# A change to a kernel

A Trainium2 kernel in raw Bass. Each change is traced through the code before it is run; then its result is given, and at the end why.

## The inputs

From the reference program:

~~~python
D_MODEL = 1024
BATCH = 1
SEQ = 256
DEPTH = 2
GRID_W = 64
CTX_LEN = 256
MLA_HEADS = 8
QK_NOPE = 64
QK_ROPE = 32
V_DIM = 64
Q_LORA = 256
KV_LORA = 128
Q_BLOCK = 128
ROPE_BASE = 10000.0
ATTN_SCALE = (QK_NOPE + QK_ROPE) ** -0.5
ATTN_W = MLA_HEADS * V_DIM
POOL_WINDOWS = (2, 4, 8, 16)
POOL_GROUPS = 4
POOL_W = D_MODEL // 2
POOL_GC = POOL_W // POOL_GROUPS
IN_W = Q_LORA + KV_LORA + QK_ROPE + POOL_W
IN_SPLITS = (Q_LORA, Q_LORA + KV_LORA, Q_LORA + KV_LORA + QK_ROPE)
MIX_W = ATTN_W + POOL_W
FNET_GROUPS = 4
FNET_GC = D_MODEL // FNET_GROUPS
D_FF_DENSE = 2816
N_EXPERTS = 8
TOP_K = 2
D_FF_EXPERT = 3584
N_EVEN = (DEPTH + 1) // 2
N_ODD = DEPTH // 2
EPS = 1e-6
kernel_name = "hybrid_mla_pool_fnet_moe_prefix_dit"
_drawn_inputs = setup_inputs
def setup_inputs(seed: int = 0) -> dict:
    key = jax.random.key(seed)
    ks = iter(jax.random.split(key, 32))
    D = D_MODEL
    HQ = MLA_HEADS * (QK_NOPE + QK_ROPE)
    HKV = MLA_HEADS * (QK_NOPE + V_DIM)
    def nrm(shape, scale):
        return jax.random.normal(next(ks), shape, jnp.float32) * scale
    return {
        "x": nrm((BATCH, SEQ, D), 1.0),
        "c": nrm((BATCH, D), 1.0),
        "ctx": nrm((BATCH, CTX_LEN, D), 1.0),
        "c_ctx": nrm((D,), 1.0),
        "ada_w": nrm((DEPTH, D, 6 * D), 0.5 * D ** -0.5),
        "ada_b": nrm((DEPTH, 6 * D), 0.02),
        "norm_mix_g": 1.0 + nrm((DEPTH, D), 0.02),
        "norm_ffn_g": 1.0 + nrm((DEPTH, D), 0.02),
        "mix_in_w": nrm((N_EVEN, D, IN_W), D ** -0.5),
        "cq_norm_g": 1.0 + nrm((N_EVEN, Q_LORA), 0.02),
        "ckv_norm_g": 1.0 + nrm((N_EVEN, KV_LORA), 0.02),
        "w_uq": nrm((N_EVEN, Q_LORA, HQ), Q_LORA ** -0.5),
        "w_ukv": nrm((N_EVEN, KV_LORA, HKV), KV_LORA ** -0.5),
        "pool_w": nrm((N_EVEN, POOL_GROUPS, POOL_GC, POOL_GC), POOL_GC ** -0.5),
        "pool_scale": 1.0 + nrm((N_EVEN, POOL_W), 0.02),
        "mix_out_w": nrm((N_EVEN, MIX_W, D), MIX_W ** -0.5),
        "ffn_w1": nrm((N_EVEN, D, D_FF_DENSE), D ** -0.5),
        "ffn_w3": nrm((N_EVEN, D, D_FF_DENSE), D ** -0.5),
        "ffn_w2": nrm((N_EVEN, D_FF_DENSE, D), D_FF_DENSE ** -0.5),
        "fnet_out_w": nrm((N_ODD, D, D), D ** -0.5),
        "router_w": nrm((N_ODD, D, N_EXPERTS), D ** -0.5),
        "moe_w1": nrm((N_ODD, N_EXPERTS, D, D_FF_EXPERT), D ** -0.5),
        "moe_w3": nrm((N_ODD, N_EXPERTS, D, D_FF_EXPERT), D ** -0.5),
        "moe_w2": nrm((N_ODD, N_EXPERTS, D_FF_EXPERT, D), D_FF_EXPERT ** -0.5),
        "final_g": 1.0 + nrm((D,), 0.02),
    }
def setup_inputs(seed=0):
    import zlib
    import numpy as np
    out = dict(_drawn_inputs(seed))
    spreads = {}
    factors = {'ctx': 4.238,
     'norm_mix_g': 6.921,
     'norm_ffn_g': 4.216,
     'cq_norm_g': 8.0,
     'ckv_norm_g': 8.0,
     'pool_scale': 6.458,
     'final_g': 2.851}
    for name, (base, spread) in spreads.items():
        noise = np.random.default_rng([zlib.crc32(name.encode()), seed]).standard_normal(out[name].shape)
        drawn = base * np.exp(spread * noise) if base else spread * noise
        out[name] = __import__('jax').numpy.asarray(drawn.astype(out[name].dtype))
    for name, factor in factors.items():
        out[name] = (out[name] * factor).astype(out[name].dtype)
    return out
~~~

## The kernel

This version passes the check below. Parts that the changes do not touch are left out, as marked.

~~~python
import math
from contextlib import ExitStack
import numpy as np
import concourse.bass as bass
from concourse import mybir
F32 = mybir.dt.float32
F32R = mybir.dt.float32r
I32 = mybir.dt.int32
ALU = mybir.AluOpType
ACT = mybir.ActivationFunctionType
AX_X = mybir.AxisListType.X
P = 128
D = 1024
KD = D // P
T = 256
TC = 256
TA = T + TC
GRID_W = 64
HEADS, NOPE, ROPE, VD = 8, 64, 32, 64
QK = NOPE + ROPE
Q_LORA, KV_LORA = 256, 128
WINDOWS = (2, 4, 8, 16)
NG = 4
GC = D // NG
HALF_GC = GC // 2 + 1
F_DENSE, F_EXPERT, EXPERTS = 2816, 3584, 8
# ... lines 27 to 30 left out
SCALE = float(QK) ** -0.5
EPS = 1e-6
CAP = 96
QUAD = 32
TRIPLES = CAP // QUAD
GROUP = 4
MAX_ROUNDS = -(-T // CAP)
# ... lines 38 to 40 left out
PIECE = 2048
RING = 14 * PIECE
FOURS = 4
STEPS = 12
# ... lines 45 to 48 left out
SPLITS_DENSE = 2
MIXER_BUFFERS = {"mixin": 3, "mixout": 4, "fnet": 3}
PRODUCTS = ((0, 0), (0, 1), (1, 0))
PAD = 8
PADDED = T + 2 * PAD
# ... lines 54 to 57 left out
    VEC[_name] = (_at, _at + _n)
    _at += _n
VECS = _at
# ... lines 61 to 67 stand in the diff
def dense_pieces():
    order = []
    for g in range(GROUPS):
        order += [("w1", g), ("w3", g)] + ([("w2", g - 1)] if g else [])
    return order + [("w2", GROUPS - 1)]
def expert_pieces():
    order = []
    for pair in range(3):
# ... lines 76 to 97 left out
def constants():
    con = np.zeros((P, CONS), np.float32)
    def put(name, a):
        con[:a.shape[0], CON[name][0]:CON[name][1]] = a
    put("ident", np.eye(P))
    put("mean", np.full((P, P), 1.0 / D))
    put("before", np.triu(np.ones((P, P)), 1))
    rot = np.zeros((QK, QK))
    half = ROPE // 4
    for b in (NOPE, NOPE + ROPE // 2):
        for j in range(half):
            rot[b + half + j, b + j] = -1.0
            rot[b + j, b + half + j] = 1.0
    put("rot", rot)
# ... lines 112 to 117 stand in the diff
    for e in range(EXPERTS):
        fold[e::QUAD, e] = 1.0
    put("fold", fold)
# ... lines 121 to 129 left out
    edge = np.ones((NG, 2, PAD))
    for g, w in enumerate(WINDOWS):
        count = np.clip(t - w // 2 + w, 0, T) - np.clip(t - w // 2, 0, T)
        edge[g] = w / np.stack([count[:PAD], count[-PAD:]])
    put("edge", np.tile(edge.reshape(1, -1), (P, 1)))
    c = np.arange(GC)
    a = 2.0 * np.pi * ((c[:, None] * c[None, :]) % GC) / GC
    half = np.concatenate([np.cos(a)[:, 0:HALF_GC], np.sin(a)[:, 0:HALF_GC]], axis=1)
# ... lines 138 to 145 left out
def build(nc, vec_d, con_d, rope_d, x_d, ctx_d, ada_d, mixa_d, mixb_d, attn_d, mixout_d, ffn_d,
          dft_d, fnet_d, router_d, moe_d, out_d):
    ctx = ExitStack()
    with ctx:
        def sb(name, cols, dt=F32):
            return ctx.enter_context(nc.sbuf_tensor(name, [P, cols], dt))
        def sem(name):
            return ctx.enter_context(nc.semaphore(name))
# ... lines 154 to 156 left out
        tail = nc.alloc_sbuf_tensor_at("tail", [P, 2816], F32, offset=ring_at + 4 * (RING + 11520))
# ... lines 158 to 161 left out
        ada = sb("ada", 2 * 96)
        moda = sb("moda", 5 * KD)
        rstd = sb("rstd", TA)
# ... lines 165 to 173 left out
        bank = [ctx.enter_context(nc.psum_tensor(f"bank{b}", [P, 512], F32)) for b in range(8)]
        def view(t, at, *dims):
            n = int(np.prod(dims))
            v = t[:, at:at + n]
            if len(dims) == 2:
                return v.rearrange("p (a b) -> p a b", a=dims[0])
            if len(dims) == 3:
                return v.rearrange("p (a b c) -> p a b c", a=dims[0], b=dims[1])
            return v
        def C(name):
            return con[:, CON[name][0]:CON[name][1]]
# ... lines 185 to 208 left out
        square_l = view(ring, scratch, KD, T)
# ... lines 210 to 214 left out
        w_ukv = view(work, 1536, 2, HEADS * VD)
        rope = view(work, 2560, 2, T)
# ... lines 217 to 223 stand in the diff
        logits_e = moe[:, 0:T]
        hiddenT = [view(moe, (n + 1) * TRIPLES * 2 * P, TRIPLES, 2 * P) for n in range(2)]
        assert TABLE == 32 and NG * PADDED == 1088
        slot_gate = small[:, 26:28]
        token_root = small[:, 240:242]
# ... lines 229 to 241 left out
        y_parts = [view(split, 4 * PIECE + n * D, D) for n in range(2)]
        spread = view(split, 4 * PIECE + 2 * D, 2, T)
        pick_group = view(split, 4 * PIECE + 2 * D + 2 * T, 2, GROUP * CAP)
        h_tok = [view(split, 2 * PIECE + n * 2 * D, 2, D) for n in range(2)]
        def plain(ap):
            return ap.bitcast(F32)
# ... lines 248 to 259 left out
        squared, mean_ready, root_ready = sem("squared"), sem("mean_ready"), sem("root_ready")
# ... lines 261 to 277 left out
        proj_ready, residual = sem("proj_ready"), sem("residual")
# ... lines 279 to 284 left out
        four_ready, four_high, four_low = sem("four_ready"), sem("four_high"), sem("four_low")
        logits_ready, logits_taken, logits_turned = sem("logits_ready"), sem("logits_taken"), sem("logits_turned")
# ... lines 287 to 297 stand in the diff
        sum_ready, sum_taken = sem("sum_ready"), sem("sum_taken")
        dve_step, pool_step = sem("dve_step"), sem("pool_step")
        out_ready, stored = sem("out_ready"), sem("stored")
        units, first_unit = [], {}
        def add(name, src, cols):
# ... lines 303 to 373 left out
        RUN_OF = {(part, u): n for n, (part, us, _, _) in enumerate(RUNS) for u in us}
        PREP = [("kr", 0)] + [("q", p) for p in range(4)] + [(kind, p) for p in range(4) for kind in ("rot", "k")] \
            + [("v", p) for p in range(4)]
        PREP_BY = ["act" if kind in ("q", "k", "v") else "dve" for kind, _ in PREP]
        NPREP = 6
# ... lines 379 to 384 stand in the diff
        ADA_TAKES = {2: 1.5, 8: 2, 10: 2.5}
        block = ctx.enter_context(nc.Block())
        @block.sync
        def _(sp):
# ... lines 389 to 422 left out
            sp.dma_start(view(ring, scratch + 13376, NG * P), attn_d[:, 2560:]).then_inc(pool_in, 16)
# ... lines 424 to 473 left out
            def link(ins):
                n_step[0] += 1
                ins.then_inc(pool_step, 1)
                pool.wait_ge(pool_step, n_step[0])
# ... lines 478 to 501 left out
        def _(act):
# ... lines 503 to 516 left out
            def per_token(b):
                return bank[b][:, 0:2 * P].rearrange("p (a b) -> p a b", a=2)[:, :, 0]
            def root(stage, source, out):
                act.wait_ge(mean_ready, stage + 1)
                nc.scalar.activation(out, source, ACT.Sqrt, bias=C("eps")).then_inc(root_ready, 1)
# ... lines 522 to 563 left out
            nc.scalar.activation(rstd[:, 0:T], bank[0][:, 0:T], ACT.Sqrt, bias=C("eps"),
                                 scale=float(D) / Q_LORA).then_inc(lora_root, 1)
            nc.scalar.activation(lora_sq[:, 1, :], bank[1][:, :], ACT.Sqrt, bias=C("eps"),
                                 scale=float(D) / KV_LORA).then_inc(lora_root, 1)
            for n, (kind, p) in enumerate(PREP):
# ... lines 569 to 572 left out
                if kind == "q":
                    nc.scalar.activation(queries[0:QK, 2 * p:2 * p + 2, :],
                                         b[0:QK, :].rearrange("p (a b) -> p a b", a=2), ACT.Copy).then_inc(prep_act, 1)
                elif kind == "k":
                    nc.scalar.activation(keys[0:NOPE, 2 * p, :], b[0:NOPE, :], ACT.Copy)
                    nc.scalar.activation(keys[0:NOPE, 2 * p + 1, :], b[NOPE:P, :], ACT.Copy).then_inc(prep_act, 1)
                else:
                    if p == 0:
                        act.wait_ge(pooled, NG)
                    nc.scalar.activation(values[:, p, :], b[:, :], ACT.Copy).then_inc(prep_act, 1)
                if (kind, p) == ("q", 3):
                    act.wait_ge(kr_roped, 1)
                    for hd in range(HEADS):
                        nc.scalar.activation(keys[NOPE:QK, hd, :], krT[NOPE:QK, :], ACT.Copy).then_inc(kr_spread, 1)
            act.wait_ge(pooled, NG)
            def turn_probs(n):
# ... lines 589 to 592 left out
                nc.scalar.activation(probsT[hd % 4][:, :, q * P:(q + 1) * P],
                                     bank[3 + n % 2][:, :].rearrange("p (a b) -> p a b", a=4), ACT.Copy).then_inc(probsT_taken, 1)
            for n in range(len(ITEMS)):
# ... lines 596 to 600 left out
                nc.scalar.activation(probs[:, n % 4, :], bank[n % 3][:, :], ACT.Exp, bias=small[:, 32 + n:33 + n],
                                     scale=SCALE, accum_out=small[:, 48 + n:49 + n]).then_inc(exp_ready, 1)
# ... lines 603 to 605 left out
            for g in range(NG):
                act.wait_ge(pool_ready, g // 2 + 1)
                nc.scalar.activation(mixed[0][:, NG + g, :], bank[3 + g // 2][:, (g % 2) * T:(g % 2) * T + T], ACT.Copy,
                                     scale=V("pool_scale")[:, g:g + 1]).then_inc(pool_high, 1)
            mixer_highs("mixout", MIXER_BUFFERS["mixout"])
            unit_wait(act, first_unit["ffn0"])
            act.wait_ge(mixer_used, first_piece["mixout"] + 5)
            nc.scalar.activation(high_d[:, 0, :], piece_view(0), ACT.Copy).then_inc(high_ready, 1)
            def squares(need):
                for k in range(KD):
                    act.wait_ge(residual, need + k + 1)
                    nc.scalar.activation(square_l[:, k, :], x[:, k, :], ACT.Square).then_inc(squared, 1)
            nc.scalar.activation(small[:, 242:243], C("eps"), ACT.Sqrt)
            squares(0)
            root(1, per_token(6), token_root)
            act.wait_ge(token_ready, 1)
            nc.scalar.activation(small[:, 243:244], C("eps"), ACT.Silu)
# ... lines 623 to 626 left out
            for q in range(1, len(DENSE)):
# ... lines 628 to 631 left out
                nc.scalar.activation(high_d[:, q % SPLITS_DENSE, :], piece_view(q), ACT.Copy).then_inc(high_ready, 1)
                done = q - SPLITS_DENSE
# ... lines 634 to 639 left out
                if done >= 0 and DENSE[done][0] == "w3":
# ... lines 641 to 644 left out
                    nc.scalar.activation(hidden_parts[g % 2][:, 0], hidden_tmp, ACT.Copy).then_inc(hidden_high, 1)
# ... lines 646 to 652 left out
            nc.scalar.activation(rows_parts[0][:, :, :, T:T + 1], dft_rows[:, :, :, 0:1], ACT.Copy).then_inc(rows_high, 1)
            for f in range(8):
# ... lines 655 to 657 left out
                nc.scalar.activation(into[:, :, P:GC], halves[:, :, 1:HALF_GC][:, :, ::-1], ACT.Copy).then_inc(spec_high, 1)
            mixer_highs("fnet", 0, 2)
            for f in range(4):
                act.wait_ge(four_ready, f + 1)
                nc.scalar.activation(fourier[0][:, 2 * f:2 * f + 2, :],
                                     bank[ROW_BANKS[f]][:, :].rearrange("p (a b) -> p a b", a=2), ACT.Copy).then_inc(four_high, 1)
# ... lines 664 to 668 left out
            def take_tok(n):
                f = TOK_ORDER[n]
                act.wait_ge(tok_ready, n + 1)
                nc.scalar.activation(h_tok[0][:, f // 2, (f % 2) * 512:(f % 2) * 512 + 512], bank[TOK_BANKS[f]][:, :], ACT.Copy).then_inc(tok_taken, 1)
            act.wait_ge(logits_ready, 1)
            nc.scalar.activation(logits_e, bank[4][:, 0:T], ACT.Copy).then_inc(logits_taken, 1)
# ... lines 675 to 678 left out
            def take_gathered(group):
                for k in range(0, KD, 2):
                    act.wait_ge(gathered, KD * group + (k + 1))
                    nc.scalar.activation(x_group[:, k, :], bank[5 + k % 3][:, 0:GROUP * CAP], ACT.Copy).then_inc(x_first, 1)
# ... lines 683 to 690 stand in the diff
                for g in range(TRIPLES):
                    if not (first and phase == 0):
                        act.wait_ge(e_turned, PHASES * TRIPLES * i + TRIPLES * (phase - 1) + g + 1)
                    nc.scalar.activation(gate_e[:, g, 0:n], bank[g][:, 0:n], ACT.Silu).then_inc(e_gate, 1)
            def expert(i, first):
                gates(i, 0, first)
# ... lines 697 to 705 stand in the diff
            for j in range(GROUP):
                expert(j, j == 0)
            act.wait_ge(loops_ready, 1)
            groups = act.value_load(loops[0:1, 0:1], min_val=EXPERTS // GROUP, max_val=EXPERTS // GROUP * MAX_ROUNDS)
            with nc.Fori(1, groups, engines=bass.OrderedEngineSet([act.engine]), hint_back_edge=True) as group:
# ... lines 711 to 720 stand in the diff
            def link(ins):
                n_step[0] += 1
                ins.then_inc(dve_step, 1)
                dve.wait_ge(dve_step, n_step[0])
            def rest(source, parts):
                return nc.vector.tensor_tensor(parts[1], source, plain(parts[0]), ALU.subtract)
            def mixer_lows(name, lo=0, hi=None):
                for m in range(first_piece[name] + lo, first_piece[name] + (len(MIXER[name]) if hi is None else hi)):
                    dve.wait_ge(mixer_high, m + 1)
                    nc.vector.tensor_tensor(mixer_part(m, 1), mixer_source(m), plain(mixer_part(m, 0)),
                                            ALU.subtract).then_inc(mixer_low, 1)
                    u = mixer_pieces[m][0]
                    if m + 1 == len(mixer_pieces) or mixer_pieces[m + 1][0] != u:
                        dve.wait_ge(mixer_low, m + 1)
                        dve.sem_inc(unit_free[unit_slot(u)], 1)
            def modulation(slot, name, lo, layer, part, who=0):
                at = 96 * layer + 2 * KD * part + who
                scale = ada[:, at:at + 2 * KD - who].rearrange("p (a b) -> p a b", b=2)[:, :, 0] if who == 0 else \
# ... lines 739 to 747 left out
            def take_ada(run):
# ... lines 749 to 752 left out
                for who in range(2):
                    out = ada[:, at:at + n].rearrange("p (a b) -> p a b", b=2)[:, :, who]
                    ins = nc.vector.tensor_tensor(out, turned[:, :, who], V("ada_b")[:, at // 2:(at + n) // 2], ALU.add)
                ins.then_inc(ada_taken, 1)
                dve.wait_ge(ada_taken, run + 1)
            def reciprocal(stage):
                dve.wait_ge(root_ready, stage + 1)
                nc.vector.reciprocal(token_root, token_root).then_inc(token_ready, 1)
                dve.wait_ge(rstd_spread, stage)
            def scale(source, target, slot, b):
# ... lines 763 to 770 left out
            def add_half(h):
# ... lines 772 to 775 left out
                total = ada_sum[:, u % 2, :]
                for k in range(4):
                    weight = cond[:, 4 * (h % 2) + k, 0:1]
                    if h % 2 == 0 and k == 0:
                        ins = nc.vector.tensor_scalar(total, half_view(h)[:, k, :], weight, None, ALU.mult)
                    else:
                        ins = nc.vector.scalar_tensor_tensor(out=total, in0=half_view(h)[:, k, :], scalar=weight, in1=total,
# ... lines 783 to 872 left out
            for n, (kind, p) in enumerate(PREP):
# ... lines 874 to 877 left out
                if kind == "kr":
                    ins = roped(lambda c: krT[NOPE:QK, 0:T], b, rope_tmp, 1)
# ... lines 880 to 999 left out
            nc.vector.tensor_scalar(mask_all, mask, float(D), None, ALU.mult).then_inc(mask_ready, 1)
            nc.vector.tensor_tensor(cols(64, 2), top2[:, :, 0], top1[:, :, 0], ALU.subtract).then_inc(gap_ready, 1)
# ... lines 1002 to 1011 left out
            def gates():
# ... lines 1013 to 1023 left out
                for r in range(1, MAX_ROUNDS):
                    link(nc.vector.tensor_scalar(cols(200 + r, 1), full, CAP * r + 0.5, None, ALU.is_gt))
                link(nc.vector.tensor_reduce(cols(210, 1), more, AX_X, ALU.add))
                link(nc.vector.tensor_scalar(cols(211, 1), cols(210, 1), float(EXPERTS // GROUP), float(EXPERTS // GROUP),
                                             ALU.mult, ALU.add))
                link(nc.vector.tensor_scalar(cols(212, 1), cols(210, 1), 1.0, None, ALU.add))
                link(nc.vector.tensor_scalar(cols(213, 1), cols(210, 1), float(STEPS * EXPERTS), float(STEPS * EXPERTS - FOURS),
# ... lines 1031 to 1042 stand in the diff
                    ins = nc.vector.tensor_tensor(pick_group[:, t, :].rearrange("p (a b) -> p a b", a=GROUP),
                                                  C("slot_of")[:, P:P + CAP].unsqueeze(1).to_broadcast(spots),
                                                  rank_at[:, t, bass.ds(GROUP * group, GROUP)].unsqueeze(2).to_broadcast(spots),
                                                  ALU.is_equal)
                ins.then_inc(group_picked, 1)
            def token_low(n):
                f = TOK_ORDER[n]
                dve.wait_ge(tok_taken, n + 1)
                half = slice((f % 2) * 512, (f % 2) * 512 + 512)
                nc.vector.tensor_tensor(h_tok[1][:, f // 2, half], bank[TOK_BANKS[f]][:, :], plain(h_tok[0][:, f // 2, half]),
                                        ALU.subtract).then_inc(tok_low, 1)
            def take_gathered(group):
                for k in range(1, KD, 2):
                    dve.wait_ge(gathered, KD * group + (k + 1))
                    nc.vector.tensor_copy(x_group[:, k, :], bank[5 + k % 3][:, 0:GROUP * CAP]).then_inc(x_second, 1)
            def take_y(done):
# ... lines 1059 to 1077 stand in the diff
                for g in range(TRIPLES):
                    dve.wait_ge(e_gate, before + (g + 1))
                    nc.vector.tensor_tensor(gate_e[:, g, 0:n], gate_e[:, g, 0:n], bank[g][:, n:2 * n],
                                            ALU.mult).then_inc(e_hidden, 1)
                for g in range(TRIPLES):
                    dve.wait_ge(e_hidden, before + (g + 1))
                    nc.vector.transpose(hiddenT[phase % 2][:, g, 0:n], gate_e[:, g, 0:n]).then_inc(e_turned, 1)
            def expert(i, first):
                hidden(i, 0)
                if not first:
# ... lines 1088 to 1100 stand in the diff
            group_picks(0)
# ... lines 1102 to 1109 stand in the diff
            group_picks(1)
            with nc.Fori(1, groups, engines=bass.OrderedEngineSet([dve.engine]), hint_back_edge=True) as group:
                take_gathered(group)
                for j in range(GROUP):
# ... lines 1114 to 1128 stand in the diff
            def unit(n, cols):
                s = unit_slot(n)
                return view(ring, s * UNIT, KD, cols)
            def ada_unit(part, u):
                n, run = first_unit[f"ada{part}_{u}"], RUN_OF[part, u]
# ... lines 1134 to 1143 left out
                pe.sem_inc(unit_free[unit_slot(n)], 1)
                if u == RUNS[run][1][-1]:
                    pe.sem_inc(rows_ready, 1)
# ... lines 1147 to 1152 left out
                    last = nc.tensor.transpose(bank[RUNS[run][3]][:, n * P:(n + 1) * P], rows[:, n * P:(n + 1) * P], C("ident"))
# ... lines 1154 to 1157 left out
            def sum_up(u):
# ... lines 1159 to 1162 left out
                for j in range(4):
                    last = mm(bank[SUM_BANKS[r]][:, 4 * n + j:4 * n + j + 1], ada_sum[:, u % 2, j * P:(j + 1) * P],
                              C("mean")[:, 0:1], start=True, stop=True)
                last.then_inc(sum_taken, 1)
                if n == 3:
                    pe.wait_ge(sum_taken, u + 1)
                    pe.sem_inc(ada_ready, 1)
            def mean(stage, before, source, b, lo=0, hi=KD):
                for k in range(lo, hi):
                    pe.wait_ge(squared, before + k + 1)
                    for t in range(2):
                        last = mm(bank[b][:, t * P:(t + 1) * P], source[:, k, t * P:(t + 1) * P], C("mean"),
                                  start=(k == 0 and t == 0), stop=(k == KD - 1), skip_group_check=True)
                if hi == KD:
                    last.then_inc(mean_ready, 1)
            def spread_root(stage, b):
                pe.wait_ge(token_ready, stage)
                for t in range(2):
                    last = mm(bank[b][:, T + t * P:T + (t + 1) * P], token_root[:, t:t + 1].to_broadcast([P, P]), C("ident"),
                              start=(t == 0), stop=(t == 1), skip_group_check=True)
                last.then_inc(rstd_spread, 1)
            def project(name, source, banks, stage, before, b):
# ... lines 1185 to 1211 left out
            pe.wait_ge(squared, 1)
# ... lines 1213 to 1216 left out
            pe.wait_ge(squared, 2)
# ... lines 1218 to 1339 left out
            for q, (kind, g) in enumerate(DENSE):
                high, low = high_d[:, q % SPLITS_DENSE, :], low_d[:, q % SPLITS_DENSE, :]
# ... lines 1342 to 1363 left out
                for n, (w, right) in enumerate(parts):
# ... lines 1365 to 1374 left out
                    else:
                        w = w.rearrange("p (a b) -> p a b", a=KD)
                        for j in range(2):
                            for k in range(KD):
                                if q == 0 and n != 1 and j == 0:
                                    pe.wait_ge(h_low if right else h_high, k + 1)
                                last = mm(bank[kind == "w3"][:, j * T:(j + 1) * T],
                                          w[:, k, j * P:(j + 1) * P], h_parts[:, right, k, :],
                                          start=(n == 0 and j == 0 and k == 0), stop=(n == 2 and k == KD - 1),
                                          skip_group_check=True)
# ... lines 1385 to 1430 left out
                            last = nc.tensor.transpose(bank[TOK_BANKS[2 * t]][:, k * P:(k + 1) * P], h[:, k, t * P:(t + 1) * P], C("ident"))
# ... lines 1432 to 1439 left out
                    last = nc.tensor.transpose(bank[TOK_BANKS[2 * t + 1]][:, j * P:(j + 1) * P], h[:, 4 + j, t * P:(t + 1) * P], C("ident"))
# ... lines 1441 to 1446 left out
            pe.sem_inc(scratch_free, 1)
# ... lines 1448 to 1451 left out
            mm(bank[5][:, 8:16], C("mean"), all0, start=False, stop=True).then_inc(rank_ready, 1)
            mm(bank[4][:, 0:8], C("mean"), all0, start=True, stop=False)
            mm(bank[4][:, 0:8], C("mean"), all1, start=False, stop=True).then_inc(counts_ready, 1)
            def gather(group):
                pe.wait_ge(group_picked, group + 1)
                for k in range(KD):
                    if k >= 3:
                        taken = x_first if k % 2 else x_second
                        pe.wait_ge(taken, KD // 2 * group + ((k - 3) // 2 + 1))
                    for n in range(2):
                        if isinstance(group, int) and k % 4 == 0:
                            pe.wait_ge(tok_low if n else tok_taken, k // 2 + 2)
                        for t in range(2):
                            last = mm(bank[5 + k % 3][:, 0:GROUP * CAP], h_tok[n][:, t, k * P:(k + 1) * P], pick_group[:, t, :],
# ... lines 1466 to 1477 stand in the diff
                step = STEP_OF["up", phase, half] + (first and phase == 0)
                count = 2 if phase == 3 else 4
                for at in range(count):
                    landed_wait(i, step, at)
                source = landed_all(step, count).rearrange("p s (k a c r) -> p s k a c r", k=4, a=4, c=4)
                for k in range(4):
                    for g in range(TRIPLES):
                        if half == 0 and k == 0 and not (first and phase == 0):
# ... lines 1486 to 1490 left out
                last.then_inc(e_used, 1)
            def down(phase, turned, i, step):
                pe.wait_ge(e_turned, turned)
                for at in range(2 if phase == 3 else 4):
                    landed_wait(i, step, at)
                    source = landed(step, at).rearrange("p (j n) -> p j n", j=2)
                    for m, (j, n, g, c, opens) in enumerate(DOWN):
                        blk = 2 * at + j
                        last = mm(bank[3 + n][c * QUAD:(c + 1) * QUAD, :],
                                  hiddenT[phase % 2][:, g, blk * QUAD:(blk + 1) * QUAD],
                                  source[:, j, n * 512:(n + 1) * 512],
                                  start=(phase == 0 and at == 0 and opens),
# ... lines 1503 to 1517 stand in the diff
                    pe.wait_ge(x_second, KD // 2 * group + 2)
                up(i, j, 0, 0, first)
                if j == 0:
                    pe.wait_ge(x_first, KD // 2 * (group + 1))
                    pe.wait_ge(x_second, KD // 2 * (group + 1))
# ... lines 1523 to 1526 left out
                if not first:
                    pe.wait_ge(spread_taken, i)
                    pe.wait_ge(part_added[3], i)
# ... lines 1530 to 1532 left out
                if not first:
                    pe.wait_ge(part_added[0], i)
                    combine(i, 3)
                    pe.wait_ge(y_low[1], i)
                down(0, PHASES * TRIPLES * i + 3, i, STEP_OF["down", 0])
                if not first:
                    pe.wait_ge(part_added[1], i)
                    pe.wait_ge(part_added[2], i)
# ... lines 1541 to 1549 left out
            for j in range(GROUP):
                expert(j, j, j == 0, 0)
            pe.wait_ge(loops_ready, 1)
            groups = pe.value_load(loops[0:1, 0:1], min_val=EXPERTS // GROUP, max_val=EXPERTS // GROUP * MAX_ROUNDS)
            with nc.Fori(1, groups, engines=bass.OrderedEngineSet([pe.engine]), hint_back_edge=True) as group:
                pe.wait_ge(part_added[3], GROUP * group)
                pe.wait_ge(spread_taken, GROUP * group)
                gather(group)
# ... lines 1558 to 1573 stand in the diff
    a = {k: np.asarray(v) for k, v in inputs.items()}
    def chunks(v):
        return v.reshape(-1, P).T
    def rows(w, cols):
        return w.reshape(KD, P, -1, cols).transpose(2, 1, 0, 3).reshape(-1, P, KD * cols)
    def dense(w1, w3, w2):
        of = {"w1": rows(w1, PAIR), "w3": rows(w3, PAIR),
              "w2": w2.reshape(GROUPS, 2, P, D).transpose(0, 2, 1, 3).reshape(GROUPS, P, PIECE)}
# ... lines 1582 to 1623 left out
~~~

## The check

Each version is built for the chip and then run in the instruction-level simulator with its race detector on. The run must end, and the outputs must be finite and agree with the reference within bounds. A version can fail by a data race, a semaphore race, a deadlock, NaN or inf, wrong values, a read of memory that it has not written, or a refusal by the build. The simulator fills memory that was never written with NaN and refuses most reads of bytes that still belong to an earlier tile.

## Change 1, to the kernel above

~~~diff
--- before.py
+++ after.py
@@ -61,7 +61,7 @@
 CON = {}
 _at = 0
 for _name, _n in (("ident", P), ("mean", P), ("before", P), ("rot", QK), ("iota8", EXPERTS),
-                  ("slot_of", 2 * P), ("edge", NG * 2 * PAD), ("first_slot", MAX_ROUNDS + 1), ("eps", 1), ("fold", EXPERTS)):
+                  ("slot_of", 2 * P), ("edge", NG * 2 * PAD), ("first_slot", MAX_ROUNDS + 1), ("slot_row", 2), ("eps", 1), ("fold", EXPERTS)):
     CON[_name] = (_at, _at + _n)
     _at += _n
 CONS = _at
@@ -112,6 +112,7 @@
     put("iota8", np.tile(np.arange(EXPERTS), (P, 1)))
     slots = np.concatenate([QUAD * g + np.arange(QUAD) for rows in Y_ROWS for g in rows])
     put("slot_of", np.tile(slots, (P, 1)))
+    put("slot_row", slots.reshape(2, P).T / D)
     put("first_slot", np.tile(1.0 + CAP * np.arange(MAX_ROUNDS + 1), (P, 1)))
     put("eps", np.full((P, 1), EPS))
     fold = np.zeros((P, EXPERTS))
@@ -217,7 +218,9 @@
         router = view(work, 3456, KD, EXPERTS)
         ada_sum = view(work, 0, 2, 512)
         x_group = view(work, 0, KD, GROUP * CAP)
-        pick = view(tail, 0, 2, 2, P)
+        turn_rank, turn_gate = view(tail, 0, 2, P), view(tail, 2 * P, 2, P)
+        moe_sum = view(tail, 4 * P, 2, D)
+        gate_junk = view(rstd, 0, 2, T)
         rank_at = view(work, 3328, 2, TABLE)
         gate_at = view(work, 3392, 2, TABLE)
         gate_e = view(moe, 0, TRIPLES, 2 * P)
@@ -287,11 +290,13 @@
         tok_ready, tok_taken, counts_ready = sem("tok_ready"), sem("tok_taken"), sem("counts_ready")
         gap_ready, odds_ready, mask_ready, rank_ready, loops_ready = (
             sem("gap_ready"), sem("odds_ready"), sem("mask_ready"), sem("rank_ready"), sem("loops_ready"))
-        pick_ready, gathered, x_first, x_second = sem("pick_ready"), sem("gathered"), sem("x_first"), sem("x_second")
+        turn_ready, gathered, x_first, x_second = sem("turn_ready"), sem("gathered"), sem("x_first"), sem("x_second")
         group_picked, tok_low = sem("group_picked"), sem("tok_low")
         e_used, e_gate, e_hidden, e_turned = sem("e_used"), sem("e_gate"), sem("e_hidden"), sem("e_turned")
         y_high, y_low = ([sem(f"{name}{n}") for n in range(2)] for name in ("y_high", "y_low"))
-        spread_turned, spread_taken = sem("spread_turned"), sem("spread_taken")
+        rank_spread, spread_taken = sem("rank_spread"), sem("spread_taken")
+        gate_turned, gate_spread, slot_gates = sem("gate_turned"), sem("gate_spread"), sem("slot_gates")
+        last_high, last_low, last_ready = sem("last_high"), sem("last_low"), sem("last_ready")
         part_ready, part_added = ([sem(f"{name}{pair}") for pair in range(4)] for name in ("part_ready", "part_added"))
         ada_done = sem("ada_done")
         half_in, half_free = [sem(f"half_in{n}") for n in range(2)], [sem(f"half_free{n}") for n in range(2)]
@@ -379,6 +384,7 @@
         def prep_taken(eng, n):
             s = prep_act if PREP_BY[n] == "act" else prep_dve
             eng.wait_ge(s, sum(b == PREP_BY[n] for b in PREP_BY[:n + 1]))
+        LAST_BANKS = (5, 7, 0, 1)
         TOK_ORDER, TOK_BANKS = (0, 2, 1, 3), (1, 3, 2, 0)
         ITEMS = [(hd, q) for hd in range(HEADS) for q in range(2)]
         ADA_ITEMS = {n: (2, (n - 1) // 2) for n in range(1, 8, 2)}
@@ -683,8 +689,7 @@
             def take_y(i, step):
                 act.wait_ge(e_used, STEPS * i + step)
                 for n in range(2):
-                    nc.scalar.activation(y_parts[0][:, n * 512:(n + 1) * 512], bank[3 + n][:, :], ACT.Copy,
-                                         scale=slot_gate[:, n:n + 1]).then_inc(y_high[n], 1)
+                    nc.scalar.activation(y_parts[0][:, n * 512:(n + 1) * 512], bank[3 + n][:, :], ACT.Copy).then_inc(y_high[n], 1)
             def gates(i, phase, first):
                 n = P if phase == 3 else 2 * P
                 act.wait_ge(e_used, STEPS * i + STEP_OF["up", phase, 1] + (first and phase == 0))
@@ -697,9 +702,6 @@
                 if not first:
                     take_y(i, STEP_LAST)
                 gates(i, 1, first)
-                act.wait_ge(spread_turned, i + 1)
-                nc.scalar.activation(slot_gate, bank[6][:, 510:512], ACT.Copy)
-                nc.scalar.activation(spread, bank[7][:, :].rearrange("p (a b) -> p a b", a=2), ACT.Copy).then_inc(spread_taken, 1)
                 gates(i, 2, first)
                 gates(i, 3, first)
             take_gathered(0)
@@ -711,10 +713,15 @@
                 take_gathered(group)
                 for j in range(GROUP):
                     expert(GROUP * group + j, False)
-            take_y(GROUP * groups, 0)
+            act.wait_ge(e_used, STEPS * GROUP * groups)
+            act.wait_ge(slot_gates, 1)
+            for pair in range(4):
+                n, at = pair // 2, 2 * P * pair
+                nc.scalar.activation(y_parts[0][:, at:at + 2 * P], bank[3 + n][:, 2 * P * (pair % 2):2 * P * (pair % 2 + 1)], ACT.Copy,
+                                     scale=slot_gate[:, n:n + 1]).then_inc(last_high, 1)
             nc.scalar.activation(small[:, 242:243], C("eps"), ACT.Sqrt)
             squares(3 * KD)
-            root(4, per_token(0), token_root)
+            root(4, per_token(6), token_root)
         @block.vector
         def _(dve):
             n_step = [0]
@@ -1031,12 +1038,15 @@
                                              ALU.mult, ALU.add))
                 link(nc.vector.tensor_copy(loops[:, :], cols(211, 3)))
                 nc.vector.memset(small[:, 31:32], 0.0).then_inc(loops_ready, 1)
-            def picks(i):
+            def turn_ranks(i):
+                for t in range(2):
+                    ins = nc.vector.tensor_scalar(turn_rank[:, t, :], C("ident"), rank_at[:, t, bass.ds(i, 1)], None, ALU.mult)
+                ins.then_inc(turn_ready, 1)
+            def take_spread(i):
+                dve.wait_ge(rank_spread, i + 1)
                 for n in range(2):
-                    for t in range(2):
-                        ins = nc.vector.tensor_scalar(pick[:, n, t, :], C("slot_of")[:, n * P:(n + 1) * P],
-                                                      rank_at[:, t, bass.ds(i, 1)], None, ALU.is_equal)
-                ins.then_inc(pick_ready, 1)
+                    ins = nc.vector.tensor_scalar(spread[:, n, :], bank[7][:, 0:T], C("slot_row")[:, n:n + 1], None, ALU.is_equal)
+                ins.then_inc(spread_taken, 1)
             def group_picks(group):
                 spots = [P, GROUP, CAP]
                 for t in range(2):
@@ -1059,19 +1069,13 @@
                 for n in range(2):
                     dve.wait_ge(y_high[n], done)
                     half = slice(n * 512, (n + 1) * 512)
-                    nc.vector.scalar_tensor_tensor(out=y_parts[1][:, half], in0=bank[3 + n][:, :], scalar=slot_gate[:, n:n + 1],
-                                                   in1=plain(y_parts[0][:, half]), op0=ALU.mult,
-                                                   op1=ALU.subtract).then_inc(y_low[n], 1)
-            def add_part(pair, last_turn=False):
-                for k in (2 * pair, 2 * pair + 1):
-                    at = 96 + 2 * (KD * 5 + k)
-                    ins = nc.vector.scalar_tensor_tensor(out=x[:, k, :], in0=bank[5 + pair % 3][:, (k % 2) * T:(k % 2) * T + T],
-                                                   scalar=ada[:, at:at + 1], in1=x[:, k, :],
-                                                   op0=ALU.mult, op1=ALU.add)
-                    if last_turn:
-                        ins.then_inc(residual, 1)
-                if not last_turn:
-                    ins.then_inc(part_added[pair], 1)
+                    nc.vector.tensor_tensor(y_parts[1][:, half], bank[3 + n][:, :], plain(y_parts[0][:, half]),
+                                            ALU.subtract).then_inc(y_low[n], 1)
+            def add_part(pair, i):
+                n, t = pair // 2, pair % 2
+                total = moe_sum[:, t, n * 512:(n + 1) * 512]
+                nc.vector.scalar_tensor_tensor(out=total, in0=bank[5 + pair % 3][:, :], scalar=gate_at[:, t, bass.ds(i, 1)],
+                                               in1=total, op0=ALU.mult, op1=ALU.add).then_inc(part_added[pair], 1)
             def hidden(i, phase):
                 n = P if phase == 3 else 2 * P
                 before = PHASES * TRIPLES * i + TRIPLES * phase
@@ -1088,13 +1092,13 @@
                     take_y(i)
                     for pair in range(3):
                         dve.wait_ge(part_ready[pair], i)
-                        add_part(pair)
+                        add_part(pair, i - 1)
                 hidden(i, 1)
                 if not first:
                     dve.wait_ge(part_ready[3], i)
-                    add_part(3)
-                dve.wait_ge(spread_turned, i + 1)
-                picks(i + 1)
+                    add_part(3, i - 1)
+                take_spread(i)
+                turn_ranks(i + 1)
                 hidden(i, 2)
                 hidden(i, 3)
             dve.sem_inc(part_added[3], 1)
@@ -1102,8 +1106,9 @@
             for n in range(4):
                 token_low(n)
             take_gathered(0)
-            picks(0)
+            turn_ranks(0)
             gates()
+            link(nc.vector.memset(moe_sum, 0.0))
             for j in range(GROUP):
                 expert(j, j == 0)
             groups = dve.value_load(loops[0:1, 0:1], min_val=EXPERTS // GROUP, max_val=EXPERTS // GROUP * MAX_ROUNDS)
@@ -1114,15 +1119,38 @@
                     expert(GROUP * group + j, False)
                 group_picks(group + 1)
             turns = GROUP * groups
-            take_y(turns)
+            for t in range(2):
+                ins = nc.vector.tensor_scalar(turn_gate[:, t, :], C("ident"), gate_at[:, t, bass.ds(turns - 1, 1)], None, ALU.mult)
+            ins.then_inc(gate_turned, 1)
+            dve.wait_ge(gate_spread, 1)
+            for n in range(2):
+                ins = nc.vector.scalar_tensor_tensor(out=gate_junk[:, n, :], in0=plain(spread[:, n, :]), scalar=float(D),
+                                                     in1=bank[6][:, 0:T], op0=ALU.mult, op1=ALU.mult,
+                                                     accum_out=slot_gate[:, n:n + 1])
+            link(ins)
+            dve.sem_inc(slot_gates, 1)
+            def last_rest(pair):
+                n, at = pair // 2, 2 * P * pair
+                dve.wait_ge(last_high, pair + 1)
+                nc.vector.scalar_tensor_tensor(out=y_parts[1][:, at:at + 2 * P], in0=bank[3 + n][:, 2 * P * (pair % 2):2 * P * (pair % 2 + 1)],
+                                               scalar=slot_gate[:, n:n + 1], in1=plain(y_parts[0][:, at:at + 2 * P]),
+                                               op0=ALU.mult, op1=ALU.subtract).then_inc(last_low, 1)
+            last_rest(0)
+            last_rest(1)
             for pair in range(4):
-                dve.wait_ge(part_ready[pair], turns)
-                add_part(pair, last_turn=True)
+                dve.wait_ge(last_ready, pair + 1)
+                for k in (2 * pair, 2 * pair + 1):
+                    at = 96 + 2 * (KD * 5 + k)
+                    nc.vector.scalar_tensor_tensor(out=x[:, k, :], in0=bank[LAST_BANKS[pair]][:, (k % 2) * T:(k % 2) * T + T],
+                                                   scalar=ada[:, at:at + 1], in1=x[:, k, :],
+                                                   op0=ALU.mult, op1=ALU.add).then_inc(residual, 1)
+                if pair < 2:
+                    last_rest(pair + 2)
             reciprocal(4)
             o = view(ring, 0, KD, T)
             for k in range(KD):
                 nc.vector.scalar_tensor_tensor(out=o[:, k, :], in0=x[:, k, :], scalar=V("final_g")[:, k:k + 1],
-                                               in1=bank[0][:, T:2 * T], op0=ALU.mult, op1=ALU.mult).then_inc(out_ready, 1)
+                                               in1=bank[6][:, T:2 * T], op0=ALU.mult, op1=ALU.mult).then_inc(out_ready, 1)
         @block.tensor
         def _(pe):
             mm = nc.tensor.matmul
@@ -1466,12 +1494,19 @@
                                       start=(n == 0 and t == 0), stop=(n == 1 and t == 1))
                     last.then_inc(gathered, 1)
             def combine(done, pair):
-                pe.wait_ge(y_low[pair // 2], done)
+                n, t = pair // 2, pair % 2
+                pe.wait_ge(y_low[n], done)
+                for high in range(2):
+                    last = mm(bank[5 + pair % 3][:, :], spread[:, n, t * P:(t + 1) * P], y_parts[high][:, n * 512:(n + 1) * 512],
+                              start=(high == 0), stop=(high == 1))
+                last.then_inc(part_ready[pair], 1)
+            def combine_last(pair):
+                pe.wait_ge(last_low, pair + 1)
                 for k in (2 * pair, 2 * pair + 1):
-                    for n in range(2):
-                        last = mm(bank[5 + pair % 3][:, (k % 2) * T:(k % 2) * T + T],
-                                  y_parts[n][:, k * P:(k + 1) * P], spread[:, k // 4, :], start=(n == 0), stop=(n == 1))
-                last.then_inc(part_ready[pair], 1)
+                    for high in range(2):
+                        last = mm(bank[LAST_BANKS[pair]][:, (k % 2) * T:(k % 2) * T + T], y_parts[high][:, k * P:(k + 1) * P],
+                                  spread[:, k // 4, :], start=False, stop=(high == 1), skip_group_check=True)
+                last.then_inc(last_ready, 1)
             def landed_wait(i, step, at):
                 pe.wait_ge(piece_in[step % FOURS][at], 16 * loads_at(i, step, at))
             def up(i, j, phase, half, first):
@@ -1503,15 +1538,10 @@
                                   stop=(phase == 3 and at == 1 and m in DOWN_ENDS), skip_group_check=True)
                 last.then_inc(e_used, 1)
             def spreads(i):
-                pe.wait_ge(pick_ready, i + 1)
-                for n in range(2):
-                    for t in range(2):
-                        mm(bank[6][:, 510 + n:511 + n], pick[:, n, t, :], gate_at[:, t, bass.ds(i, 1)],
-                           start=(t == 0), stop=(t == 1))
-                for n in range(2):
-                    for t in range(2):
-                        last = nc.tensor.transpose(bank[7][:, n * T + t * P:n * T + (t + 1) * P], pick[:, n, t, :], C("ident"))
-                last.then_inc(spread_turned, 1)
+                pe.wait_ge(turn_ready, i + 1)
+                for t in range(2):
+                    last = mm(bank[7][:, t * P:(t + 1) * P], C("mean"), turn_rank[:, t, :], start=True, stop=True)
+                last.then_inc(rank_spread, 1)
             def expert(i, j, first, group):
                 if j == 0:
                     pe.wait_ge(x_first, KD // 2 * group + 2)
@@ -1558,16 +1588,23 @@
                 for j in range(GROUP):
                     expert(GROUP * group + j, j, False, group)
             turns = GROUP * groups
+            pe.wait_ge(gate_turned, 1)
+            for t in range(2):
+                last = mm(bank[6][:, t * P:(t + 1) * P], C("mean"), turn_gate[:, t, :], start=True, stop=True)
+            last.then_inc(gate_spread, 1)
             down(3, PHASES * TRIPLES * turns, turns, 0)
             pe.wait_ge(part_added[3], turns)
             pe.wait_ge(spread_taken, turns)
-            for pair in range(3):
-                combine(turns, pair)
-            mean(4, 2 + 3 * KD, square_l, 0, 0, 2)
-            pe.wait_ge(residual, 3 * KD + 2)
-            combine(turns, 3)
-            mean(4, 2 + 3 * KD, square_l, 0, 2)
-            spread_root(4, 0)
+            for k in range(KD):
+                for t in range(2):
+                    mm(bank[LAST_BANKS[k // 2]][:, (k % 2) * T + t * P:(k % 2) * T + (t + 1) * P], moe_sum[:, t, k * P:(k + 1) * P],
+                       C("ident"), start=(k % 2 == 0 and t == 0), stop=False, skip_group_check=True)
+            for pair in range(4):
+                combine_last(pair)
+                if pair >= 2:
+                    mean(4, 2 + 3 * KD, square_l, 6, 2 * (pair - 2), 2 * (pair - 1))
+            mean(4, 2 + 3 * KD, square_l, 6, 4)
+            spread_root(4, 6)
 def kernel(**inputs):
     import concourse.bacc as _bacc
     from concourse.bass_utils import run_bass_kernel_spmd as _run
~~~

### Trace

1. The diff in order.
- `CON` gains `slot_row` (2 columns), and `constants` fills it with `slots / D`.
- `pick` in `tail` becomes `turn_rank`, `turn_gate` and `moe_sum`. `gate_junk` is laid over `rstd`.
- Semaphores are renamed (`turn_ready`, `rank_spread`), and six are added.
- `LAST_BANKS = (5, 7, 0, 1)` is new.
- ACT: `take_y` loses its scale, the `slot_gate`/`spread` copies go, and the tail uses `last_high` and bank 6.
- DVE: `turn_ranks`, `take_spread`, the new `add_part`, a memset and a new ending.
- PE: `combine` turned to tokens × features, `combine_last`, `spreads` into bank 7 only, and a new ending.

2. Extents. `moe_sum` covers tail columns 512 to 512+2048 = 2560, within 2816. `turn_rank` is 0–255 and `turn_gate` 256–511, disjoint. `gate_junk` is 512 columns and `rstd` is TA = 512. `slots` has 2·4·32 = 256 entries when each `Y_ROWS` row names four quadrants, as the old 2·P `slot_of` required, so `reshape(2, P).T` is [128, 2]. Other views of `tail` are on left-out lines.

3. Is the spread equality exact? `turn_rank[:, t, :]` is diag(rank). The matmul with `C("mean")` (all 1/1024) puts rank[token]/1024 in every row of bank 7. Each sum has one nonzero term, and 1/1024 is a power of two. `slot_row` is slot/1024, so `is_equal` gives what transposing `pick` gave, in layout [slot, n, token]. Only columns 0:256 are written, and only `bank[7][:, 0:T]` is read.

4. Do `turn_rank`, `spread` and bank 7 survive reuse?
- Turn 0: `turn_ranks(0)` raises `turn_ready` to 1, `spreads(0)` raises `rank_spread` to 1, DVE passes `rank_spread, i + 1`, writes `spread`, and only then runs `turn_ranks(1)`. PE has finished reading `turn_rank`.
- Turn 5: before `take_spread(5)` DVE has passed `part_ready[3], 5`, so all four combines of turn 4 have read `spread`.
- PE's combine in turn i waits `spread_taken, i`, now raised by DVE after its reads of bank 7, so bank 7 is free for pair 2.
- Last `turn_ranks` index is 24 at most, inside TABLE = 32.
The removed ACT wait has no consumer left.

5. Does the new combine compute the same sum? For pair 0..3, (n, t) = (0,0),(0,1),(1,0),(1,1). `spread[:, n, tP:]` transposed times `y_parts[high][:, n*512:]` gives [token, 512 features], one full bank. The old code paired `spread[:, k // 4, :]` with feature half k//4, so n agrees. `add_part(pair, i - 1)` weights by `gate_at[:, t, i-1]`, the turn whose y is combined; previously `spreads(i-1)` gathered that same column into `slot_gate`. The gate has moved from slot to token, and one-hot spread makes these equal.

6. Accumulation in `moe_sum`. The linked memset completes before `expert(0, True)`. Pair p writes its own quarter once a turn. The next write to that quarter follows `part_ready[p]`, which PE raises only after passing `part_added` for the previous turn. With the initial `dve.sem_inc(part_added[3], 1)`, the value after turn i is i+1, so PE's wait for i covers the previous add. Banks 5, 6, 7 keep their old order: pair 3 reuses bank 5 after `part_added[0], i`.

7. The final turn. Let turns = 8. Turn 7 adds turn 6's y, so `part_added[3]` = 1 + 7 = 8 and PE's wait for 8 passes. Turn 7's y remains in banks 3 and 4. `turn_gate` uses column 7. PE writes bank 6 columns 0:256 after `gate_turned`; pair 1's read of bank 6 ended earlier. The stt multiplies spread·1024·gate/1024 and its accumulator column is the slot's gate. It has one PSUM input and one SBUF input. That `accum_out` sums here rests on the builder; the Trainium skill lists accumulator outputs on Vector ops without naming this form.

8. Can the ending deadlock? PE waits `gate_turned`, which DVE raises after `hidden(7, 3)`, needing only `up` work already issued. Then `down(3)` gives `e_used` 12·8 = 96, the ACT's wait. ACT raises `last_high` 1..4. DVE runs rests 0, 1, which raise `last_low` to 2. PE issues combine 0, 1, then needs `last_low` 3, raised by `last_rest(2)` after `last_ready` 1 and the pair 0 add. PE's mean for k 0,1 follows combine 2 and needs `residual` 3·KD+2, raised by the pair 0 add. Every wait is met in turn.

9. PSUM flags. The loop starts each of banks 5, 7, 0, 1 only at even k, t = 0, and the other three quarters overwrite cleared bits. All later `combine_last` matmuls use start=False and add. The PSUM page of the Trainium skill gives exactly that behaviour. The ident matmul turns [token, feature] into [feature, token]. Banks 0 and 1 were last read in phase 3, covered by the `e_turned` wait in `down`. Means go to bank 6, apart from banks DVE reads meanwhile.

10. Do ACT and DVE meet in bank 3? ACT copies pair 0 from bank 3 columns 0:256, then pair 1 from columns 256:512 with no wait. DVE's `last_rest(0)` passes at `last_high` 1 and reads bank 3. Two reads of one bank on two engines can overlap. The PSUM page of the Trainium skill says chip collisions include reads against reads, so this is a genuine hazard on silicon. The bytes are not changed by either, so no data race over bytes arises. Passing code has ACT copying `bank[3 + g // 2]` for g = 0 and 1 back to back; the DVE half of that step is left out, so it cannot settle whether the detector counts two reads. This stays open.

11. `y_parts` reuse: ACT overwrites after `e_used` 96, which PE raises after `combine(7, 3)`; DVE's half also follows `last_high`. `spread_root(4, 6)` writes bank 6 after `token_ready`, and output reads columns T:2T of bank 6. These agree.

12. Arithmetic, counts and buffer reuse agree throughout. The riskiest access is the read pair on bank 3 in `last_rest`, with the `accum_out` form and `tail` overlay smaller risks. No write conflicts with it, and the wait on `last_high` orders the shared bytes of `y_parts`. The forecast is a pass, with a PSUM bank conflict as the chief alternative.

Verdict before the run: it passes the check (chance of passing: 68 in 100).

### Result

The version failed with a data race.

~~~text
PsumBankConflict: PSUM bank conflict (core 0): DVE READ(bank3) and the earlier Activation READ(bank3) both use PSUM bank 3, partitions 0-31, and nothing orders them: the earlier instruction is Activation instruction #368 and engine DVE is only synchronized with Activation instructions through #367.
Prior Instruction I-1859 : ACT Activation out=[dt.float32r@split_50_set+8448:[[14336, 128], [1, 256]]] in=[dt.float32@bank3_set+256:[[512, 128], [1, 256]], 0, dt.float32@small_set+26:[[244, 128], [1, 1]], 0] func=ActivationFunctionType.Copy  update:S[last_high]++1
Current Instruction I-3704 : DVE TensorScalarPtr wait:S[last_high]>=1 out=[dt.float32r@split_50_set+9216:[[14336, 128], [1, 256]]] in=[dt.float32@bank3_set:[[512, 128], [1, 256]], dt.float32@small_set+26:[[244, 128], [1, 1]], dt.float32@split_50_set+8192:[[14336, 128], [1, 256]]] op0=AluOpType.mult reverse0=False op1=AluOpType.subtract reverse1=False apply_transpose=False is_tensor_scalar_addr=False is_scalar_tensor_tensor=True is_tensor_tensor_scan=False negate_second_output=False  update:S[last_low]++1
~~~

## Trying a fix

Step 10 found it: DVE's I-3704, released at `last_high` 1, reads bank 3 while Activation's #368 (I-1859), the pair 1 copy, still may. Pairs 2 and 3 repeat this on bank 4. `last_rest` must await both copies of its bank: count `2 * n + 2`.

~~~diff
--- before.py
+++ after.py
@@ -1132,5 +1132,5 @@
             def last_rest(pair):
                 n, at = pair // 2, 2 * P * pair
-                dve.wait_ge(last_high, pair + 1)
+                dve.wait_ge(last_high, 2 * n + 2)
                 nc.vector.scalar_tensor_tensor(out=y_parts[1][:, at:at + 2 * P], in0=bank[3 + n][:, 2 * P * (pair % 2):2 * P * (pair % 2 + 1)],
                                                scalar=slot_gate[:, n:n + 1], in1=plain(y_parts[0][:, at:at + 2 * P]),
~~~

`last_rest(0)` now starts after both bank 3 copies, and `last_rest(2)` after both bank 4 copies; by then ACT has left the bank. The four copies need only `e_used` and `slot_gates`, so counts 2 and 4 are always reached and no cycle forms. The remaining risk is a second fault in the ending, which the first error cut short: the accumulation in `LAST_BANKS`, or bank 6. Both agree when recounted, so a pass is likely. Chance of passing: 87 in 100.

The patched version passed the check.

The run confirms that awaiting both copies of a bank ends the conflict; it passed in the simulator, not on a chip. Bank 4's half was not tested alone. The patch cures the fault: it ends the overlap of `last_rest(0)` with pair 1's copy and of `last_rest(2)` with pair 3's, and leaves the change whole. "must await both copies of its bank" is too strong: ACT's second copy of each bank could instead wait for DVE's first rest on `last_low`.

## Why change 1 failed

The PSUM page of the Trainium skill decides it: two engines may not touch one bank and quadrant at once, reads included, and disjoint columns do not help. On a chip, ScalarE-read with VectorE-read was measured to raise `PSUM_COLLISION`, mostly with wrong data. Before the change there was one ACT read per bank: `y_high[n]` rose after the only copy of `bank[3 + n]`.

The trace in hindsight. Step 10 found the very pair, and cited the page that forbids it, then let it go: "The bytes are not changed by either, so no data race over bytes arises." The step itself called the pair "a genuine hazard on silicon", so the finding should have stood. It looked for guidance in `bank[3 + g // 2]`, whose DVE half is not printed, and missed the printed `take_y`, where `dve.wait_ge(y_high[n], done)` follows ACT's single read of each bank. That contrast shows what the new four-quarter loop lost. The patched version restores it by having `last_rest` wait for the last ACT copy of its bank.

Step 12 repeats the error: "No write conflicts with it" is not the test. The counts that decide steps 4, 7 and 8 (24 as the last index, 8 for `part_added[3]`, 96 for `e_used`) hold.

To carry over. When a change splits one engine's read of a PSUM bank into several instructions, check that every access of another engine to that bank in the same quadrants, a read included, is ordered against every one of them, not only the one whose semaphore it waits on; disjoint columns and read-only access do not excuse it.
